# A change to a kernel

A Trainium2 kernel in raw Bass. Each change is traced through the code before it is run; then its result is given, and at the end why.

## The inputs

From the reference program:

~~~python
D_MODEL = 1024
BATCH = 1
SEQ = 256
DEPTH = 2
GRID_W = 64
CTX_LEN = 256
EPS = 1e-6
N_MOD = 6
MLA_HEADS = 4
Q_LORA = 256
KV_LORA = 128
QK_NOPE = 64
QK_ROPE = 32
V_HEAD = 64
MLA_WIDTH = MLA_HEADS * V_HEAD
MLA_SCALE = (QK_NOPE + QK_ROPE) ** -0.5
ROPE_THETA = 10000.0
Q_BLOCK = 128
SC_WIDTH = 256
SC_KERNEL = 3
SSD_HEADS = 8
SSD_HEAD_DIM = 64
SSD_WIDTH = SSD_HEADS * SSD_HEAD_DIM
SSD_GROUPS = 2
SSD_STATE = 64
SSD_CONV = 3
SSD_CHUNK = 128
SSD_GN = SSD_GROUPS * SSD_STATE
SSD_XBC = SSD_WIDTH + 2 * SSD_GN
D_MIX = MLA_WIDTH + SC_WIDTH + SSD_WIDTH
IN_MLA = Q_LORA + KV_LORA + QK_ROPE
IN_SC = 3 * SC_WIDTH
IN_SSD = SSD_WIDTH + SSD_XBC + 2 * SSD_HEADS
D_IN = IN_MLA + IN_SC + IN_SSD
D_FF = 4 * D_MODEL
HEAD_DIM = 64
PLE_DIM = 256
BLOCK = 128
N_MIXERS = 3
LN_EPS = 1e-5
DEEPNORM_ALPHA = (2 * DEPTH) ** 0.25
DEEPNORM_BETA = (8 * DEPTH) ** -0.25
A_GROUPS = ((128, 1), (512, 4), (2048, 16))
A_HEADS = D_MODEL // HEAD_DIM
A_WIDTH = A_HEADS * HEAD_DIM
def setup_inputs(seed=0):
    out = dict(first_inputs(seed))
    for name, value in second_inputs(seed + 1).items():
        if name != "x":
            out[name + "_2"] = value
    return out
def setup_inputs(seed=0):
    import zlib
    import numpy as np
    out = dict(_drawn_inputs(seed))
    spreads = {}
    factors = {'ctx': 4.209,
     'mla_q_norm': 8.0,
     'w_uq': 3.072,
     'mla_kv_norm': 8.0,
     'ssd_conv_b': 8.0,
     'ssd_d': 30.777,
     'b_sinks_2': 8.0,
     'ssd_a_log': 7.032,
     'ssd_dt_bias': 2.987,
     'ssd_norm': 3.229}
    for name, (base, spread) in spreads.items():
        noise = np.random.default_rng([zlib.crc32(name.encode()), seed]).standard_normal(out[name].shape)
        drawn = base * np.exp(spread * noise) if base else spread * noise
        out[name] = jnp.asarray(drawn.astype(out[name].dtype))
    for name, factor in factors.items():
        out[name] = (out[name] * factor).astype(out[name].dtype)
    return out
~~~

## The kernel

This version passes the check below. Parts that the changes do not touch are left out, as marked.

~~~python
import math
import numpy as np
import concourse.bass as bass
from concourse import mybir
F32 = mybir.dt.float32
F32R = mybir.dt.float32r
ALU = mybir.AluOpType
ACT = mybir.ActivationFunctionType
AX = mybir.AxisListType
P = 128
D = 1024
KC = D // P
SEQ = 256
# ... lines 14 to 26 left out
CHUNKS = T // P
# ... lines 28 to 31 left out
HEAD = 64
HEADS = 16
SCALE = HEAD ** -0.5
RAW_SLOTS, HALF_SLOTS = 3, 4
# ... lines 36 to 58 left out
    inv = np.float32(10000.0) ** (-np.arange(0, half, 2, dtype=np.float32) / np.float32(half))
# ... lines 60 to 98 left out
    newest = [None]
    def tick(self, *keys):
        self.n += 1
        Signal.newest[0] = self
        for k in keys:
            self.mine[k] = self.n
        return self.sem, 1
    def at(self, key):
        return self.counts[key] if self.counts is not None else 1
class Waits:
    def __init__(self, engine):
        self.engine, self.reached = engine, {}
    def wait_ge(self, signal, value):
        if value > self.reached.get(signal.name, 0):
            self.reached[signal.name] = value
            self.engine.wait_ge(signal.sem, value)
class Unit:
    def __init__(self, kind, loads, n, key, id, blocks, x, t=None):
        self.kind, self.loads, self.n, self.key, self.id = kind, loads, n, key, id
# ... lines 118 to 120 left out
def build(nc, A, out, counts):
# ... lines 122 to 152 left out
    s_e2 = signal("e2")
# ... lines 154 to 202 left out
    s_mx2 = signal("mx2")
    s_norm_sum = signal("norm_sum")
    s_o2 = signal("o2")
# ... lines 206 to 208 left out
    s_p2 = signal("p2")
# ... lines 210 to 218 left out
    s_parts_y2 = signal("parts_y2")
    s_pj = signal("pj")
    s_pt2 = signal("pt2")
# ... lines 222 to 224 left out
    s_rope2 = signal("rope2")
    s_rs = signal("rs")
    s_s2 = signal("s2")
# ... lines 228 to 244 left out
    s_t2 = signal("t2")
    s_u_out = signal("u_out")
    s_v2 = signal("v2")
# ... lines 248 to 263 left out
    s_y2_hi = signal("y2_hi")
    s_y_copy = signal("y_copy")
    s_ya = signal("ya")
    s_yh = signal("yh")
    s_z2 = signal("z2")
    base = (nc.sbuf_base + 63) // 64 * 64
    end = nc.sbuf_usable_end
    where = {"at": base}
    def at(name, shape, offset, dt=F32):
        return nc.alloc_sbuf_tensor_at(name, shape, dt, offset=offset).ap()
    def size(shape):
        return (int(np.prod(shape[1:])) * 4 + 31) // 32 * 32
    def place(name, shape, dt=F32):
# ... lines 277 to 280 left out
    def region(start, items):
        made = []
        for name, shape, *dt in items:
            made.append(at(name, shape, start, *dt))
            start += size(shape)
        assert start <= end, (items[-1][0], start, end)
        return made, start
    raw = [place(f"raw{i}", [P, 8 * UNIT_COLS]) for i in range(RAW_SLOTS)]
    weights_at = where["at"]
# ... lines 290 to 292 left out
    wlo = [place(f"wlo{i}", [P, HALF], F32R) for i in range(HALF_SLOTS)]
    XT = place("XT", [P, KC, T])
# ... lines 295 to 300 stand in the diff
    last = place("last_sb", [P, 2, P])
    sel_r = at("sel_r", [P, 16, P], where["at"], F32R)
# ... lines 303 to 316 left out
    sinks = place("sinks_sb", [P, HEADS])
    sinks8 = place("sinks8_sb", [P, HEADS])
    eps_c = place("eps_c", [P, 2])
    small = place("small", [P, 64])
# ... lines 321 to 344 left out
    (QC, CK, KR, GC, GB, CV0, CV1), o = region(U0, [("QC", [P, 2, T]), ("CK", [P, T]), ("KR", [P, T]), ("GC", [P, 2, T]), ("GB", [P, 2, T]), ("CV0", [P, T]), ("CV1", [P, T])])
    (XP0, XP1, TP), o = region(o, [("XP0", [P, 2, 258]), ("XP1", [P, 2, 258]), ("TP", [P, 2, 2, 258])])
    (Sin, ST, XTK), o = region(U0, [("Sin", [P, 4, 512]), ("ST", [P, 4, 512]), ("XTK", [P, 4, 640])])
    SQS, RSS = XC[:, 0:4, :], XC[:, 4:6, :]
    CST = at("CST", [P, T], R5 + 10 * size([P, T]), F32R)
    (FH, FL), _ = region(R5, [("FH", [P, KC, T], F32R), ("FL", [P, KC, T], F32R)])
    HX, HXL = (at(n, [P, KC, SEQ], phase(o, 192), F32R) for n, o in (("HX", R3), ("HXL", R3 + size([P, KC, T]))))
    FX, FXL = (at(n, [P, KC, SEQ], phase(o, 192), F32R) for n, o in (("FX", R5), ("FXL", R5 + size([P, KC, T]))))
    (R320, R321, FQ0, FQ1), _ = region(R5 + 2 * size([P, KC, T]), [(n, [P, T]) for n in ("R320", "R321", "FQ0", "FQ1")])
    XP, CV, PR, PT = [XP0, XP1], [CV0, CV1], [[PR0, PR1], [PR2, PR3]], [PT0, PT1]
    MM_, Ce, ec, Bd = [M0, M1], [Ce0, Ce1], [ec0, ec1], [[Bd0, Bd1], [E00, E01], [E10, E11], [M0, M1]]
# ... lines 356 to 363 stand in the diff
    S0 = o
    (AQ0, AQ1, AK0, AK1, AV0, AV1), o = region(o, [(n, [P, 3, 2, SEQ]) for n in ("AQ0", "AQ1", "AK0", "AK1", "AV0", "AV1")])
    (V32, PJ, SQ8, YO0, YO1), _ = region(S0, [("V32", [P, KC, SEQ]), ("PJ", [P, KC, SEQ]), ("SQ8", [P, KC, SEQ])] + [(f"YO{i}", [P, D]) for i in (0, 1)])
    YO = [YO0, YO1]
    SH, RR, YA, AP_, AZ, AQ, AK, AV = [SH0, SH1], [RR0, RR1], [YA0, YA1], [AP0, AP1], [AZ0, AZ1], [AQ0, AQ1], [AK0, AK1], [AV0, AV1]
# ... lines 369 to 375 stand in the diff
    rope_in = nc.alloc_semaphore("rope_in")
    x_in = nc.alloc_semaphore("x_in")
# ... lines 378 to 382 left out
    units, steps = [], []
    def fm(w, rows, col, n, blocks, kind, key, x, t, between=None):
        src = w[rows:rows + D, col:col + n].rearrange("(k p) n -> p k n", p=P)
# ... lines 386 to 394 left out
    def proj_unit(i, part, between=None):
# ... lines 396 to 482 left out
        steps.append(("mod_fuse", l, "g2"))
        steps.append(("post", l, "ffn"))
# ... lines 485 to 497 stand in the diff
            for hq in range(4):
# ... lines 499 to 523 stand in the diff
        proj_unit(i, 1)
        steps.append(("ln", i))
# ... lines 526 to 533 left out
    for n, u in enumerate(split_units):
# ... lines 535 to 539 left out
    mods = [u.key for u in units if u.kind == "mod"]
# ... lines 541 to 549 stand in the diff
    def segs(t):
        return [(s, slice(SEQ * s, SEQ * s + SEQ)) for s in (0, 1) if t[0] <= SEQ * s < t[1]]
# ... lines 552 to 561 left out
    def parts(kind, l, which=None):
# ... lines 563 to 565 left out
    def part(i, kind, l, which, k, t):
        pair, t0 = parts(kind, l, which)
        return pair[i][:, k, t.start - t0:t.stop - t0]
    def hi_part(*where_):
        return part(0, *where_)
    def lo_part(*where_):
        return part(1, *where_)
    def x_parts(u):
        kind = u.x[0]
        if kind in ("h", "y", "f"):
            return parts(kind, *(u.x[1:] if kind == "h" else u.x[1:2]))
# ... lines 577 to 582 stand in the diff
    ctx_block = block.__enter__()
    @ctx_block.sync
    def _(engine):
        sp = Waits(engine)
        def load(dst, src, s):
            nc.sync.dma_start(dst, src).then_inc(s, 16)
        load(ident, A["k_ident"], vec_in)
        for name, (r, m) in VEC2.items():
            src = {"c": A["c"][0], "c_ctx": A["c_ctx"]}.get(name)
            if src is None:
                src = A[name[:4] + "_2"][int(name[-1])]
# ... lines 594 to 600 left out
        def constant_tables():
# ... lines 602 to 611 left out
            nc.sync.dma_start(sinks, A["b_sinks_2"][0].partition_broadcast(P)).then_inc(consts_in, 16)
# ... lines 613 to 615 left out
        for u in units:
# ... lines 617 to 621 left out
            if u.id >= RAW_SLOTS:
                before = units[u.id - RAW_SLOTS]
# ... lines 624 to 627 left out
            for off, width, src in u.loads:
                dst = raw[u.id % RAW_SLOTS][:, off:off + width].rearrange("p (k n) -> p k n", n=u.n)
# ... lines 630 to 644 left out
    def _(engine):
        pe = Waits(engine)
        readers = [()] * 8
        def acquire(b, *read_by):
            for signal, key in readers[b]:
                pe.wait_ge(signal, signal.at(key))
            readers[b] = read_by
            return banks[b]
# ... lines 653 to 767 left out
        def total(summed, key, src, n, ready, ready_key, read_by):
# ... lines 769 to 879 left out
        def ssd_head(l, h):
            cc = range(CHUNKS) if l == 0 else range(2, 4)
# ... lines 882 to 911 left out
        def norm_sum(l, which):
            t = ALL if which == "mix" else t_of(l)
            b = acquire(7, (s_inv, ("n", l, which)))
            for k in range(KC):
                pe.wait_ge(s_sq, s_sq.at(("n", l, which, k)))
                nc.tensor.matmul(b[:, 0:t[1] - t[0]], ones, SQ[k % 2][:, t[0]:t[1]], start=k == 0, stop=k == KC - 1)\
                    .then_inc(*s_norm_sum.tick(("n", l, which, k), *([("n", l, which)] if k == KC - 1 else [])))
# ... lines 919 to 980 stand in the diff
            b = acquire(7, (s_inv, ("ln", i)))
# ... lines 982 to 985 left out
        def p_split(i):
            engine.wait_ge(masks_in, 64)
            b = acquire(6, (s_p_lo, i))
# ... lines 989 to 1001 left out
        for st in steps:
# ... lines 1003 to 1038 left out
                ssd_state(*args)
            elif kind == "ssd_head":
# ... lines 1041 to 1056 stand in the diff
                ln_sum(*args)
            elif kind == "ln":
# ... lines 1059 to 1062 left out
    def _(engine):
        act = Waits(engine)
        f = nc.scalar.activation
        Signal.newest[0] = None
# ... lines 1067 to 1079 left out
        late = []
        def run_late():
            while late:
                late.pop(0)()
                act.wait_ge(*so_far())
        def bank(u, bi):
            act.wait_ge(s_gemm, s_gemm.at(("blk", u.id, bi)))
            return banks[bank_of[(u.id, bi)]]
        def square_y(l, which, m):
# ... lines 1089 to 1095 left out
            f(SQ[m % 2][:, t[0]:t[1]], YM[:, m, t[0]:t[1]], ACT.Square, scale=2 * D ** -0.5).then_inc(*s_sq.tick(("p", l, which, m)))
        xp_turn = [0]
        sh_turn = [0]
        def unit(u):
# ... lines 1100 to 1114 left out
            elif kind == "win":
                l, part = u.key
                if part == "val":
                    return
                for bi, (c0, m) in enumerate(u.blocks):
                    b = bank(u, bi)
                    t = u.t[bi]
                    ps = b[0:m, 0:t[1] - t[0]]
# ... lines 1123 to 1127 left out
                    elif part in ("q", "gc", "gb"):
                        dst = {"q": QC, "gc": GC, "gb": GB}[part]
# ... lines 1130 to 1171 left out
            elif kind in ("aq", "ak") or kind == "bkv":
                for bi in ((0, 1) if kind != "bkv" else (0,)):
                    b = bank(u, bi)
                    key = u.key + ((kind, bi) if kind != "bkv" else ("kb", 0))
                    if sh_turn[0] >= 2:
                        act.wait_ge(s_rope2, s_rope2.at(("n", sh_turn[0] - 2)))
# ... lines 1178 to 1182 left out
                if kind == "bkv":
                    for tt in (0, 1):
                        b = bank(u, 1)
                        b = banks[bank_of[(u.id, 1 + tt)]]
                        src = b[:, 0:P].rearrange("p (h d) -> p h d", h=2)
                        for dup in (0, 1):
                            ins = f(AV[0][:, 0:2, tt, 64 * dup:64 * dup + 64], src, ACT.Copy)
                        ins.then_inc(*s_vb2.tick(tt))
# ... lines 1191 to 1203 stand in the diff
                i, part = u.key
                for n in range(4):
                    if n == 2:
                        splits(u.halves_next)
                    m = 4 * part + n
                    f(PJ[:, m, :], bank(u, n)[:, 0:SEQ], ACT.Copy).then_inc(*s_pj.tick((i, m)))
                splits(u.halves_ahead)
            elif kind == "gate":
                i, j = u.key
                for bi in (0, 1):
# ... lines 1214 to 1216 left out
                    f(SH[m % 2], bank(u, bi)[:, 0:SEQ], ACT.Sigmoid).then_inc(*s_sg.tick(u.key + (bi,)))
                    if i == 0:
                        def part(m=m):
                            act.wait_ge(s_x2_new, s_x2_new.at((0, m)))
                            f(parts2("x2", 1)[0][:, m, :], XT[:, m, SEQ:T], ACT.Copy).then_inc(*s_x2_hi.tick((1, m)))
# ... lines 1222 to 1224 left out
        def rows(i):
            n = VEC_ROWS if i < 2 else VEC2_ROWS
            act.wait_ge(s_init_t, s_init_t.at(("vec", i)))
            f(VT[i][:, 0:n], banks[bank_of[("vec", i)]][:, 0:n], ACT.Copy).then_inc(*s_vt.tick(i))
        def init_x():
            run_late()
            for k in range(KC):
                act.wait_ge(s_init_t, s_init_t.at(("x", k)))
                f(XT[:, k, :], banks[bank_of[("x", k)]], ACT.Copy).then_inc(*s_xt.tick(k))
        def silu_c():
# ... lines 1235 to 1238 left out
            f(cs[:, :, 0:2], cs32.rearrange("p c k -> p k c"), ACT.Copy).then_inc(*s_cs.tick(0))
        def half_root(summed, key, src, dst, eps):
            act.wait_ge(summed, summed.at(key))
            f(dst, src, ACT.Abs_reciprocal_sqrt, bias=eps_c[:, eps:eps + 1]).then_inc(*s_rs.tick(key))
# ... lines 1243 to 1301 left out
        def mla_att(att, i):
# ... lines 1303 to 1310 left out
            if i < len(att):
                nk = T if att[i][2] else SEQ
                for j in (0, 1):
                    act.wait_ge(s_mla_mx, s_mla_mx.at((att[i], j)))
                    c = 8 * (i % 2)
                    f(PR[i % 2][j][:, 0:nk], banks[3 + j][:, 0:nk], ACT.Exp, bias=small[:, c + 2 + j:c + 3 + j], scale=MLA_SCALE,
                      accum_out=small[:, c + 4 + j:c + 5 + j]).then_inc(*s_mla_e.tick((att[i], j)))
# ... lines 1318 to 1337 left out
        def ssd_g(l):
# ... lines 1339 to 1343 left out
            for g in (0, 1):
                act.wait_ge(s_ssd_gt, s_ssd_gt.at((l, g)))
                f(GT[:, g, :], banks[5 + 2 * g], ACT.Copy).then_inc(*s_gt.tick((l, g)))
        def ssd_state(l, c):
            act.wait_ge(s_ssd_st, s_ssd_st.at((l, c, 1)))
            f(ST[:, c, :], banks[3 + c % 2], ACT.Copy).then_inc(*s_st.tick((l, c)))
        def ssd_head(l, h):
            cc = range(CHUNKS) if l == 0 else range(2, 4)
            t0 = cc[0] * P
            if h < SSD_HEADS:
# ... lines 1354 to 1356 left out
                for d in (0, 1):
                    r = slice(64 * d, 64 * d + 64)
                    act.wait_ge(s_ssd_row, s_ssd_row.at((l, h, d)))
                    f(ec[h % 2][r, t0:T], banks[3 + d][r, 0:T - t0], ACT.Exp).then_inc(*s_ecs.tick((l, h, d)))
# ... lines 1361 to 1367 left out
        def ssd_out(l):
# ... lines 1369 to 1371 left out
            for k in range(4):
                f(hi_part("y", l, None, k, sl), YM[:, k, sl], ACT.Copy).then_inc(*s_yh.tick((l, k)))
            for j in range(4):
                act.wait_ge(s_gz, s_gz.at((l, j)))
                f(SQS[:, j, sl], YM[:, 4 + j, sl], ACT.Square, scale=2 * 256 ** -0.5).then_inc(*s_ssd_sq.tick((l, j)))
            for g in (0, 1):
                half_root(s_ssd_sum, ("ssd", l, g), banks[3 + g][:, 0:t[1] - t[0]], RSS[:, g, sl], 0)
        def y_split(l):
            t = t_of(l)
            sl = slice(t[0], t[1])
# ... lines 1382 to 1416 stand in the diff
            act.wait_ge(*so_far())
            if kind == "unit":
# ... lines 1419 to 1433 left out
            elif kind == "consts":
                engine.wait_ge(consts_in, 16 * CONSTS)
                f(sel_r[0:48], sel[0:48], ACT.Copy).then_inc(*s_sel.tick(0))
# ... lines 1437 to 1463 left out
                y_split(*args)
            elif kind == "split2":
# ... lines 1466 to 1479 stand in the diff
                f(PH, banks[6].rearrange("p (k t) -> p k t", k=2), ACT.Copy).then_inc(*s_p_hi.tick(i))
            elif kind == "ln_sum":
                i = args[0]
                act.wait_ge(s_ln_total, s_ln_total.at((i, "mean")))
                f(SH[0], banks[7][:, 0:SEQ], ACT.Copy, scale=1.0 / D).then_inc(*s_ln_stat.tick((i, "mean")))
                for k in range(KC):
                    act.wait_ge(s_ln_d, s_ln_d.at((i, k)))
                    f(SQ8[:, k, :], V32[:, k, :], ACT.Square, scale=2 * D ** -0.5).then_inc(*s_ln_sq.tick((i, k)))
            elif kind == "ln":
# ... lines 1489 to 1491 left out
                for k in range(KC):
                    act.wait_ge(s_ln_v, s_ln_v.at((i, k)))
                    f(parts2("g2", i)[0][:, k, :], V32[:, k, :], ACT.Identity, bias=vec2(f"ln_b{i}", k)).then_inc(*s_g2_hi.tick((i, k)))
                for k in range(KC):
                    f(XT[:, k, SEQ:T], V32[:, k, :], ACT.Identity, bias=vec2(f"ln_b{i}", k)).then_inc(*s_ln_x.tick((i, k)))
            elif kind == "out":
                run_late()
                for j in (0, 1):
                    for half in (0, 1):
                        act.wait_ge(s_out_t, s_out_t.at((j, half)))
                        f(YO[j][:, 512 * half:512 * half + 512], banks[3 + half], ACT.Copy).then_inc(*s_out_rows.tick((j, half)))
    @ctx_block.vector
    def _(engine):
        dve = Waits(engine)
        v = nc.vector
        Signal.newest[0] = None
# ... lines 1508 to 1517 left out
        late = []
        def run_late():
            while late:
                late.pop(0)()
                dve.wait_ge(*so_far())
        def chain(ins):
            ins.then_inc(*s_dve_chain.tick(s_dve_chain.n))
            dve.wait_ge(*so_far())
        def bank(u, bi):
            dve.wait_ge(s_gemm, s_gemm.at(("blk", u.id, bi)))
            return banks[bank_of[(u.id, bi)]]
        def rest(dst, src, hi, ready):
            v.tensor_tensor(dst, src, hi.bitcast(F32), ALU.subtract).then_inc(*ready)
# ... lines 1531 to 1540 left out
        def unit(u):
# ... lines 1542 to 1552 left out
            elif kind == "win":
                l, part = u.key
# ... lines 1555 to 1609 left out
            elif kind in ("aq", "ak", "bkv"):
                for bi in ((0, 1) if kind != "bkv" else (0,)):
                    n = sh_turn[0]
                    b = bank(u, bi)
                    key = u.key + ((kind, bi) if kind != "bkv" else ("kb", 0))
                    i, hq, g = (1, 0, 0) if kind == "bkv" else u.key
# ... lines 1616 to 1618 left out
                    dve.wait_ge(s_cos2, s_cos2.at(key))
# ... lines 1620 to 1626 stand in the diff
                    else:
                        for kv in (0, 1):
                            for dup in (0, 1):
                                r, o = slice(64 * kv, 64 * kv + 64), slice(64 * dup, 64 * dup + 64)
                                ins = v.tensor_tensor(AK[0][o, 0, kv, :], RR[n % 2][r], SH[n % 2][r], ALU.add)
                        ins.then_inc(*s_rope2.tick(key, ("n", n)))
                    sh_turn[0] += 1
            elif kind == "out2":
                i, j = u.key
                for bi in (0, 1):
                    m = 2 * j + bi
                    v.scalar_tensor_tensor(out=V32[:, m, :], in0=XT[:, m, SEQ:T], scalar=ALPHA, in1=bank(u, bi)[:, 0:SEQ],
                                           op0=ALU.mult, op1=ALU.add).then_inc(*s_v32.tick(u.key + (bi,)))
                    def add(i=i, m=m):
# ... lines 1641 to 1650 left out
            elif kind == "gate":
                i, j = u.key
                for bi in (0, 1):
# ... lines 1654 to 1659 left out
                    v.tensor_tensor(XT[:, m, SEQ:T], XT[:, m, SEQ:T], RR[m % 2], ALU.add).then_inc(*s_x2_new.tick((i, m)))
                    if i == 0:
                        def part(m=m):
                            dve.wait_ge(s_x2_hi, s_x2_hi.at((1, m)))
                            dve.wait_ge(s_x2_new, s_x2_new.at((0, m)))
                            hi, lo = parts2("x2", 1)
                            rest(lo[:, m, :], XT[:, m, SEQ:T], hi[:, m, :], s_parts2.tick((1, m)))
                        late.append(part)
        def conv(l, name, j, blocks, src, dst, signal, key, s0=0):
# ... lines 1669 to 1708 left out
        def norm(l, which):
# ... lines 1710 to 1714 left out
            def low(k):
                dve.wait_ge(s_hh, s_hh.at((l, which, k)))
                dve.wait_ge(s_h32, s_h32.at((l, which, k)))
                rest(lo_part("h", l, which, k, sl), H32[k % 2][:, sl], hi_part("h", l, which, k, sl), s_parts.tick((l, which, k)))
# ... lines 1719 to 1818 left out
        def ssd_dt(l):
            dve.wait_ge(s_ssd_a, s_ssd_a.at((l, "dt")))
            ps = banks[5][:, 0:64].rearrange("p (c h) -> p c h", c=4)
# ... lines 1822 to 1886 left out
        def ssd_head(l, h):
            cc = range(CHUNKS) if l == 0 else range(2, 4)
# ... lines 1889 to 1934 left out
        def y_split(l):
            t = t_of(l)
            sl = slice(t[0], t[1])
            dve.wait_ge(s_ssd_yn, s_ssd_yn.at((l, 3)))
# ... lines 1939 to 1992 stand in the diff
            dve.wait_ge(*so_far())
            if kind == "unit":
                unit(args[0])
            elif kind == "silu_c":
                v.memset(cs, 0.0).then_inc(*s_cs_zero.tick(0))
                engine.wait_ge(vec_in, 16 * (1 + len(VEC2)))
                v.tensor_reduce(pick, ident.rearrange("p (q j) -> p j q", q=4)[:, 0:2, :], AX.X, ALU.add).then_inc(*s_pick.tick(0))
# ... lines 2000 to 2007 left out
            elif kind == "consts":
                engine.wait_ge(consts_in, 16 * CONSTS)
                v.tensor_scalar(sinks8, sinks, 1.0 / SCALE, None, ALU.mult).then_inc(*s_sinks8.tick(0))
# ... lines 2011 to 2037 left out
                y_split(*args)
# ... lines 2039 to 2052 stand in the diff
                v.tensor_tensor(PL_, banks[6].rearrange("p (k t) -> p k t", k=2), PH.bitcast(F32), ALU.subtract)\
                    .then_inc(*s_p_lo.tick(i))
            elif kind == "ln_sum":
                i = args[0]
                run_late()
# ... lines 2058 to 2060 left out
            elif kind == "ln":
# ... lines 2062 to 2064 left out
                hi, lo = parts2("g2", i)
# ... lines 2066 to 2076 left out
    def _(engine):
        pool = Waits(engine)
        Signal.newest[0] = None
# ... lines 2080 to 2082 left out
        nc.gpsimd.memset(small, 0.0).then_inc(*s_ones.tick(1))
        for l in range(LAYERS):
            for name, (r, m) in VEC.items():
                src = A[name][l]
                if name in ("sc_conv_w", "ssd_conv_w"):
                    src = src.rearrange("a (b p) -> (a b) p", p=P)
                else:
                    src = src.rearrange("(a p) -> a p", p=P)
                nc.gpsimd.dma_start(vrow[r:r + m, l, :], src).then_inc(rows_in, 16)
        for st in steps:
# ... lines 2093 to 2166 left out
def kernel(**inputs):
# ... lines 2168 to 2172 left out
    def program(counts):
        nc = _bacc.Bacc("TRN2", target_bir_lowering=False, num_devices=1)
        arrays, A = {}, {}
        for name in _INS:
            a = _np.ascontiguousarray(inputs[name])
            arrays[f"in_{name}_dram"] = a
            A[name] = nc.dram_tensor(f"in_{name}_dram", a.shape, _mybir.dt.from_np(a.dtype), kind="ExternalInput").ap()
        for name, a in tables.items():
            arrays[f"k_{name}_dram"] = a
            A["k_" + name] = nc.dram_tensor(f"k_{name}_dram", a.shape, _mybir.dt.from_np(a.dtype), kind="ExternalInput").ap()
# ... lines 2183 to 2188 left out
~~~

## The check

Each version is built for the chip and then run in the instruction-level simulator with its race detector on. The run must end, and the outputs must be finite and agree with the reference within bounds. A version can fail by a data race, a semaphore race, a deadlock, NaN or inf, wrong values, a read of memory that it has not written, or a refusal by the build. The simulator fills memory that was never written with NaN and refuses most reads of bytes that still belong to an earlier tile.

## Change 1, to the kernel above

~~~diff
--- before.py
+++ after.py
@@ -295,6 +295,7 @@
     ident = place("ident_sb", [P, P])
     ones = place("ones_sb", [P, P])
     rope = place("rope_sb", [P, 2, SEQ])
+    APT = at("APT", [P, 2, 1152], where["at"])
     axial = place("axial_sb", [P, 2, SEQ])
     tri = place("tri_sb", [P, 2, P])
     tri_neg = place("tri_neg_sb", [P, 2, P])
@@ -356,8 +357,7 @@
     XN, H32, SQ, R32, FQ = [XN0, XN1, XN2, XN3], [H320, H321], [SQ0, SQ1], [R320, R321], [FQ0, FQ1]
     (HA, LA_, YH, YL), o = region(phase(R3, 192), [("HA", [P, KC, SEQ], F32R), ("LA2", [P, KC, SEQ], F32R), ("YH", [P, KC, SEQ], F32R), ("YL", [P, KC, SEQ], F32R)])
     (mask_a, mask_b, ptok), o = region(o, [("mask_a_sb", [P, 1152]), ("mask_b_sb", [P, 384]), ("ptok", [P, 2, LAYERS, 256])])
-    (SH0, SH1, RR0, RR1, YA0, YA1, A0), o = region(o, [(n, [P, SEQ]) for n in ("SH0", "SH1", "RR0", "RR1")] + [("YA0", [P, 2, SEQ]), ("YA1", [P, 2, SEQ]), ("APT", [P, 1152])])
-    APT = A0
+    (SH0, SH1, RR0, RR1, YA0, YA1, A0), o = region(o, [(n, [P, SEQ]) for n in ("SH0", "SH1", "RR0", "RR1")] + [("YA0", [P, 2, SEQ]), ("YA1", [P, 2, SEQ]), ("spare", [P, 1152])])
     (PH, PL_), _ = region(o, [("PH", [P, 2, SEQ], F32R), ("PLo", [P, 2, SEQ], F32R)])
     (AP0, AP1), o = region(o, [("AP0", [P, 1152]), ("AP1", [P, 1152])])
     (AZ0, AZ1), o = region(o, [("AZ0", [P, 2, SEQ]), ("AZ1", [P, 2, SEQ])])
@@ -369,7 +369,8 @@
     banks = [nc.alloc_psum_tensor(f"bank{i}", [P, 512], F32).ap() for i in range(4)]
     wide = nc.alloc_psum_tensor("bank45", [P, 1024], F32).ap()
     banks += [wide[:, 0:512], wide[:, 512:1024]]
-    banks += [nc.alloc_psum_tensor(f"bank{i}", [P, 512], F32).ap() for i in (6, 7)]
+    wide_odd = nc.alloc_psum_tensor("bank67", [P, 1024], F32).ap()
+    banks += [wide_odd[:, 0:512], wide_odd[:, 512:1024]]
     bank_of = {}
     raw_in = [nc.alloc_semaphore(f"raw_in{i}") for i in range(RAW_SLOTS)]
     consts_in = nc.alloc_semaphore("consts_in")
@@ -485,13 +486,31 @@
     seq2 = [(0, SEQ)] * 2
     steps.append(("split2", 0))
     aw = A["a_w_in_2"][0]
-    heads = []
-    def att2_step():
-        n = len(heads)
-        i = n // (HEADS + 2)
-        h = n % (HEADS + 2)
-        heads.append(n)
-        steps.append(("att2", *((i, h - lag) if 0 <= h - lag < HEADS else None for lag in range(3))))
+    PAIRS = HEADS // 2
+    a_slots = {}
+    for p, at_units in enumerate(((10, 11, 13, 14), (14, 15, 17, 18), (20, 21, 23, 24), (24, 25, 27, 28),
+                                  (30, 31, 32, 33), (33, 34, 35, 36), (36, 37, 38, 40), (39, 40, 41, 42))):
+        for kind, n in zip(("att2_first", "att2_second", "att2_turn", "att2_pv"), at_units):
+            a_slots.setdefault(n, []).append((kind, (0, p)))
+    def a_step(n):
+        for kind in ("att2_pv", "att2_turn", "att2_first", "att2_second"):
+            for st in a_slots.get(n, []):
+                if st[0] == kind:
+                    steps.append(st)
+    def a_tail():
+        a_step(41)
+        a_step(42)
+    b_turn = [0]
+    def b_step():
+        p = b_turn[0]
+        b_turn[0] += 1
+        if p >= 2:
+            steps.append(("att2_pv", (1, p - 2)))
+        if 1 <= p <= PAIRS:
+            steps.append(("att2_turn", (1, p - 1)))
+        if p < PAIRS:
+            steps.append(("att2_first", (1, p)))
+            steps.append(("att2_second", (1, p)))
     for i in range(LAYERS):
         x = ("x2", i)
         if i == 0:
@@ -499,25 +518,19 @@
                 us = [(3 * g * D + off + 256 * hq, "a" + what, g) for g in range(3) for what, off in (("q", 0), ("k", D))]
                 us += [(9 * D + 256 * hq, "az", 0)] + [(3 * g * D + 2 * D + 256 * hq, "av", g) for g in range(3)]
                 for n, (col, kind, g) in enumerate(us):
+                    a_step(10 * hq + n)
                     fm(aw, 0, col, 256, two, kind, (i, hq, g), x, seq2)
-                    if hq > 0 and n < 4 or hq == 3 and n >= 7:
-                        att2_step()
-            att2_step()
-            att2_step()
+            a_step(40)
         else:
             src = A["b_w_in_2"][0]
             fm(src, 0, D, 256, [(0, P), (P, P)], "bkv", (i, 0), x, seq2)
             for n, (kind, hq) in enumerate((("aq", 0), ("az", 0), ("aq", 1), ("az", 1), ("aq", 2), ("az", 2), ("aq", 3), ("az", 3))):
                 fm(src, 0, 256 * hq + (D + 256 if kind == "az" else 0), 256, two, kind, (i, hq, 0), x, seq2,
-                   att2_step if n >= 1 else None)
-                if n >= 1:
-                    att2_step()
-            att2_step()
-            att2_step()
-            att2_step()
+                   b_step if n == 7 else None)
+                b_step()
         for j in range(4):
             fm(A["a_w_out_2" if i == 0 else "b_w_out_2"][0], 0, 256 * j, 256, two, "out2", (i, j), ("y2", i), seq2,
-               att2_step if j == 0 else None)
+               (a_tail if i == 0 else b_step) if j == 0 else None)
         steps.append(("p_split", i))
         steps.append(("ln_sum", i))
         proj_unit(i, 0)
@@ -541,9 +554,6 @@
     mod_no = {key: n for n, key in enumerate(mods)}
     last_win = {u.key[0]: u.id for u in units if u.kind == "win"}
     mla_last = {l: (l, MLA_HEADS - 1, 1) for l in range(LAYERS)}
-    all_heads = [st[1] for st in steps if st[0] == "att2" and st[1]]
-    before_head = dict(zip(all_heads, [None] + all_heads[:-1]))
-    before_head[None] = None
     mod_step = {st[1].key: n for n, st in enumerate(steps) if st[0] == "unit" and st[1].kind == "mod"}
     def half_size(u):
         return 2 * u.n if u.kind == "proj" else 4 * u.n
@@ -577,6 +587,14 @@
         if kind == "p2":
             return (PH, PL_), 0
         return parts2(kind, u.x[1]), 0
+    def att_p(ip, e):
+        i, p = ip
+        return AP_[e] if i == 0 else AP_[e][:, 384 * (p % 2):384 * (p % 2) + 384]
+    def att_pt(ip, e):
+        i, p = ip
+        return APT[:, e, :] if i == 0 else APT[:, e, 384 * (p % 2):384 * (p % 2) + 384]
+    def att_col(ip, what, e=0, part=0):
+        return 16 + 20 * (ip[1] % 2) + 4 * what + 2 * e + part
     def parts2(kind, i):
         return (HA, LA_) if (kind == "y2") == (i == 1) else (YH, YL)
     block = nc.Block()
@@ -919,62 +937,79 @@
         def post(l, which):
             t = t_of(l)
             total(s_norm_sum, ("p", l, which), ACC[:, t[0]:t[1]], t[1] - t[0], s_acc, ("p", l, which, KC - 1), (s_inv, ("p", l, which)))
-        def att2(ih):
-            i, h = ih
+        def att2_scores(ip, part):
+            i, p = ip
             G = 3 if i == 0 else 1
-            buf, hl = (h // 4) % 2, h % 4
-            blk, r = hl // 2, slice(64 * (hl % 2), 64 * (hl % 2) + 64)
+            buf, blk = (p // 2) % 2, p % 2
             q = AQ[buf]
-            b0 = acquire(3, (s_mx2, (ih, 0)))
-            acquire(4, (s_mx2, (ih, 1)))
-            acquire(5, (s_mx2, (ih, 1)))
+            if i == 0 and part == 0:
+                dst = [acquire(3 + 3 * e, (s_mx2, (ip, part, e))) for e in (0, 1)]
+            elif i == 0:
+                for b in range(4, 8):
+                    acquire(b, (s_mx2, (ip, part, b // 6)))
+                dst = [wide, wide_odd]
+            elif part == 0:
+                dst = [acquire(3 + 3 * e, (s_mx2, (ip, 1, e))) for e in (0, 1)]
+            else:
+                dst = [banks[3][:, P:], banks[6][:, P:]]
+            n = P if part == 0 else SEQ
             for g in range(G):
-                pe.wait_ge(s_rope2, s_rope2.at((i, h // 4, g, "aq", blk)))
-                if i == 0:
-                    pe.wait_ge(s_rope2, s_rope2.at((i, h // 4, g, "ak", blk)))
-                    k_ = AK[buf][r, g, blk, :]
-                else:
-                    pe.wait_ge(s_rope2, s_rope2.at((1, 0, "kb", 0)))
-                    k_ = AK[0][r, 0, h // 8, :]
-                nc.tensor.matmul(b0[:, g * P:(g + 1) * P], q[r, g, blk, 0:P], k_[:, 0:P], start=True, stop=True)
-                ins = nc.tensor.matmul(wide[:, g * SEQ:(g + 1) * SEQ], q[r, g, blk, P:SEQ], k_, start=True, stop=True)
-            ins.then_inc(*s_s2.tick(ih))
-        def att2_turn(ih, batches):
-            i, h = ih
+                pe.wait_ge(s_rope2, s_rope2.at((i, p // 2, g, "aq", blk)))
+                pe.wait_ge(s_rope2, s_rope2.at((i, p // 2, g, "ak", blk) if i == 0 else (1, 0, "kb", 0)))
+                for e in (0, 1):
+                    r = slice(64 * e, 64 * e + 64)
+                    k_ = AK[buf][r, g, blk, :] if i == 0 else AK[0][r, 0, p // 4, :]
+                    ins = nc.tensor.matmul(dst[e][:, g * n:(g + 1) * n], q[r, g, blk, part * P:part * P + P], k_[:, 0:n],
+                                           start=True, stop=True)
+            ins.then_inc(*s_s2.tick((ip, part)))
+        def att2_turn(ip):
+            i, p = ip
             G = 3 if i == 0 else 1
-            p_ = AP_[h % 2]
-            pe.wait_ge(s_p2, s_p2.at((ih, 1)))
+            pe.wait_ge(s_p2, s_p2.at(ip))
             dst = []
             for g in range(G):
                 dst += [(g * SEQ, g * P), (g * SEQ + P, G * P + g * SEQ)]
             for g in range(G):
                 dst += [(G * SEQ + g * P, G * P + g * SEQ + P)]
-            for n in batches:
-                b = acquire(6 if n % 2 == 0 else 7, (s_pt2, (ih, n)))
-                for o, src in dst:
-                    if o // 512 == n:
-                        ins = nc.tensor.transpose(b[:, o % 512:o % 512 + P], p_[:, src:src + P], ident)
-                ins.then_inc(*s_t2.tick((ih, n)))
-        def att2_pv(ih):
-            i, h = ih
+            for n in range(3 if i == 0 else 1):
+                for e in (0, 1):
+                    if i == 1:
+                        b = acquire(4 + 3 * e, (s_pt2, (ip, 0, e)))
+                    elif n < 2:
+                        b = acquire(3 + 3 * e + n, (s_pt2, (ip, n, e)))
+                    elif e == 0:
+                        b = acquire(5, (s_pt2, (ip, 2, 0)))
+                    for o, src in dst:
+                        if o // 512 == n:
+                            to = o % 512 + (P * e if n == 2 else 0)
+                            ins = nc.tensor.transpose(b[:, to:to + P], att_p(ip, e)[:, src:src + P], ident)
+                    if n < 2:
+                        ins.then_inc(*s_t2.tick((ip, n, e)))
+            if i == 0:
+                ins.then_inc(*s_t2.tick((ip, 2, 0)))
+        def att2_pv(ip):
+            i, p = ip
             G = 3 if i == 0 else 1
-            buf, hl = (h // 4) % 2, h % 4
-            blk = hl // 2
-            pe.wait_ge(s_pt2, s_pt2.at((ih, (G * 384 - 1) // 512)))
-            b = acquire(7, (s_ya, ih))
+            buf, blk = (p // 2) % 2, p % 2
+            b = acquire(5, (s_ya, ip))
+            for e in (0, 1):
+                pe.wait_ge(s_pt2, s_pt2.at((ip, 2, 0) if i == 0 else (ip, 0, e)))
             if i == 0:
                 for g in range(G):
-                    pe.wait_ge(s_v2, s_v2.at((i, h // 4, g, 0)))
-                    pe.wait_ge(s_v2, s_v2.at((i, h // 4, g, 1)))
+                    pe.wait_ge(s_v2, s_v2.at((i, p // 2, g, 0)))
+                    pe.wait_ge(s_v2, s_v2.at((i, p // 2, g, 1)))
             else:
                 pe.wait_ge(s_vb2, s_vb2.at(1))
-            def v(g, kt):
-                return AV[buf][:, g, kt, blk * P:blk * P + P] if i == 0 else AV[0][:, h // 8, kt, 0:P]
+            def v(g, kt, e):
+                return AV[buf][:, g, kt, blk * P + 64 * e:blk * P + 64 * e + 64] if i == 0 else AV[0][:, p // 4, kt, 64 * e:64 * e + 64]
             for g in range(G):
-                nc.tensor.matmul(b[:, 0:SEQ], v(g, 0), APT[:, g * SEQ:(g + 1) * SEQ], start=g == 0, stop=False)
+                for e in (0, 1):
+                    nc.tensor.matmul(b[64 * e:64 * e + 64, 0:SEQ], v(g, 0, e), att_pt(ip, e)[:, g * SEQ:(g + 1) * SEQ], start=g == 0, stop=False)
             for g in range(G):
-                ins = nc.tensor.matmul(b[:, P:SEQ], v(g, 1), APT[:, G * SEQ + g * P:G * SEQ + (g + 1) * P], start=False, stop=g == G - 1)
-            ins.then_inc(*s_o2.tick(ih))
+                for e in (0, 1):
+                    ins = nc.tensor.matmul(b[64 * e:64 * e + 64, P:SEQ], v(g, 1, e), att_pt(ip, e)[:, G * SEQ + g * P:G * SEQ + (g + 1) * P],
+                                           start=False, stop=g == G - 1)
+            ins.then_inc(*s_o2.tick(ip))
         def ln_sum(i):
             total(s_ln_total, (i, "mean"), RR[0], SEQ, s_ln_acc, (i, "mean"), (s_ln_stat, (i, "mean")))
         def ln(i):
@@ -1041,16 +1076,14 @@
                 ssd_head(*args)
             elif kind == "ssd_out":
                 ssd_out(*args)
-            elif kind == "att2":
-                newest, next_, oldest = args
-                if oldest:
-                    att2_pv(oldest)
-                if next_:
-                    att2_turn(next_, (0,))
-                if newest:
-                    att2(newest)
-                if next_ and next_[0] == 0:
-                    att2_turn(next_, (1, 2))
+            elif kind == "att2_first":
+                att2_scores(*args, 0)
+            elif kind == "att2_second":
+                att2_scores(*args, 1)
+            elif kind == "att2_turn":
+                att2_turn(*args)
+            elif kind == "att2_pv":
+                att2_pv(*args)
             elif kind == "p_split":
                 p_split(*args)
             elif kind == "ln_sum":
@@ -1191,13 +1224,13 @@
             elif kind == "av":
                 i, hq, g = u.key
                 if hq >= 2:
-                    act.wait_ge(s_o2, s_o2.at((i, 4 * (hq - 2) + 3)))
+                    act.wait_ge(s_o2, s_o2.at((i, 2 * (hq - 2) + 1)))
                 for bi in (0, 1):
                     f(AV[hq % 2][:, g, bi, :], bank(u, bi)[:, 0:256], ACT.Copy).then_inc(*s_v2.tick(u.key + (bi,)))
             elif kind == "az":
                 i, hq, g = u.key
                 if hq >= 2:
-                    act.wait_ge(s_ya, s_ya.at((i, 4 * (hq - 2) + 3)))
+                    act.wait_ge(s_ya, s_ya.at((i, 2 * (hq - 2) + 1)))
                 for bi in (0, 1):
                     f(AZ[hq % 2][:, bi, :], bank(u, bi)[:, 0:SEQ], ACT.Silu).then_inc(*s_z2.tick(u.key + (bi,)))
             elif kind == "proj":
@@ -1382,35 +1415,41 @@
             for k in range(4, KC):
                 act.wait_ge(s_ssd_yn, s_ssd_yn.at((l, k - 4)))
                 f(hi_part("y", l, None, k, sl), YM[:, k, sl], ACT.Copy).then_inc(*s_yh.tick((l, k)))
-        def att2(ih):
-            i, h = ih
+        def att2_exp(ip, part):
+            i, p = ip
             G = 3 if i == 0 else 1
-            c = 16 + 16 * (h % 2)
-            p_ = AP_[h % 2]
-            for j, (a, n) in enumerate(((0, G * P), (G * P, G * SEQ))):
-                act.wait_ge(s_mx2, s_mx2.at((ih, 2 + j)))
-                f(p_[:, a:a + n], p_[:, a:a + n], ACT.Exp, bias=small[:, c + 2 + j:c + 3 + j], scale=SCALE,
-                  accum_out=small[:, c + 4 + j:c + 5 + j]).then_inc(*s_e2.tick((ih, j)))
+            a, n = (0, G * P) if part == 0 else (G * P, G * SEQ)
+            act.wait_ge(s_mx2, s_mx2.at((ip, "neg", part)))
+            for e in (0, 1):
+                neg, total = att_col(ip, 1, e, part), att_col(ip, 2, e, part)
+                p_ = att_p(ip, e)
+                f(p_[:, a:a + n], p_[:, a:a + n], ACT.Exp, bias=small[:, neg:neg + 1], scale=SCALE,
+                  accum_out=small[:, total:total + 1]).then_inc(*s_e2.tick((ip, part, e)))
                 if i == 1:
-                    f(small[:, c + 8 + j:c + 9 + j], sinks[:, h:h + 1], ACT.Exp, bias=small[:, c + 2 + j:c + 3 + j])\
-                        .then_inc(*s_e2.tick((ih, j), (ih, "sink", j)))
-        def att2_turn(ih):
-            i, h = ih
-            G = 3 if i == 0 else 1
-            prev = before_head[ih]
-            if prev:
-                act.wait_ge(s_o2, s_o2.at(prev))
-            for n in range((G * 384 + 511) // 512):
-                w = min(512, G * 384 - 512 * n)
-                act.wait_ge(s_t2, s_t2.at((ih, n)))
-                f(APT[:, 512 * n:512 * n + w], banks[6 if n % 2 == 0 else 7][:, 0:w], ACT.Copy).then_inc(*s_pt2.tick((ih, n)))
-        def att2_y(ih):
-            i, h = ih
-            if h % 4 == 3:
-                act.wait_ge(s_ya, s_ya.at(ih))
-                for b in (0, 1):
-                    k = 2 * (h // 4) + b
-                    f(parts2("y2", i)[0][:, k, :], YA[(h // 4) % 2][:, b, :], ACT.Copy).then_inc(*s_y2_hi.tick((i, k)))
+                    sink = att_col(ip, 4, e, part)
+                    f(small[:, sink:sink + 1], sinks[:, 2 * p + e:2 * p + e + 1], ACT.Exp, bias=small[:, neg:neg + 1])\
+                        .then_inc(*s_e2.tick((ip, part, e)))
+        def att2_turn(ip):
+            i, p = ip
+            if p >= (1 if i == 0 else 2):
+                act.wait_ge(s_o2, s_o2.at((i, p - 1 if i == 0 else p - 2)))
+            elif i == 1:
+                act.wait_ge(s_o2, s_o2.at((0, PAIRS - 1)))
+            if i == 0:
+                for n in (0, 1):
+                    for e in (0, 1):
+                        act.wait_ge(s_t2, s_t2.at((ip, n, e)))
+                        f(APT[:, e, 512 * n:512 * n + 512], banks[3 + 3 * e + n], ACT.Copy).then_inc(*s_pt2.tick((ip, n, e)))
+                act.wait_ge(s_t2, s_t2.at((ip, 2, 0)))
+                f(APT[:, :, 1024:1152], banks[5][:, 0:SEQ].rearrange("p (e q) -> p e q", e=2), ACT.Copy).then_inc(*s_pt2.tick((ip, 2, 0)))
+            else:
+                for e in (0, 1):
+                    act.wait_ge(s_t2, s_t2.at((ip, 0, e)))
+                    f(att_pt(ip, e), banks[4 + 3 * e][:, 0:384], ACT.Copy).then_inc(*s_pt2.tick((ip, 0, e)))
+        def att2_y(ip):
+            i, p = ip
+            act.wait_ge(s_ya, s_ya.at(ip))
+            f(parts2("y2", i)[0][:, p, :], YA[(p // 2) % 2][:, p % 2, :], ACT.Copy).then_inc(*s_y2_hi.tick(ip))
         act.wait_ge(s_ones, s_ones.at(1))
         for st in steps:
             kind, args = st[0], st[1:]
@@ -1466,14 +1505,14 @@
                 for k in range(KC):
                     act.wait_ge(s_x_new, s_x_new.at((1, "ffn", k)))
                     f(HA[:, k, :], XT[:, k, SEQ:T], ACT.Copy).then_inc(*s_x2_hi.tick((0, k)))
-            elif kind == "att2":
-                newest, next_, oldest = args
-                if next_:
-                    att2_turn(next_)
-                if newest:
-                    att2(newest)
-                if oldest:
-                    att2_y(oldest)
+            elif kind == "att2_first":
+                att2_exp(*args, 0)
+            elif kind == "att2_second":
+                att2_exp(*args, 1)
+            elif kind == "att2_turn":
+                att2_turn(*args)
+            elif kind == "att2_pv":
+                att2_y(*args)
             elif kind == "p_split":
                 i = args[0]
                 act.wait_ge(s_p_t, s_p_t.at(i))
@@ -1620,7 +1659,7 @@
                     dve.wait_ge(s_sin2, s_sin2.at(n))
                     if kind != "bkv":
                         if hq >= 2:
-                            dve.wait_ge(s_s2, s_s2.at((i, 4 * (hq - 2) + 3)))
+                            dve.wait_ge(s_s2, s_s2.at(((i, 2 * (hq - 2) + 1), 1)))
                         dst = (AQ if kind == "aq" else AK)[hq % 2]
                         v.tensor_tensor(dst[:, g, bi, :], RR[n % 2], SH[n % 2], ALU.add)\
                             .then_inc(*s_rope2.tick(key, ("n", n)))
@@ -1939,54 +1978,68 @@
             for k in range(4, KC):
                 dve.wait_ge(s_yh, s_yh.at((l, k)))
                 rest(lo_part("y", l, None, k, sl), YM[:, k, sl], hi_part("y", l, None, k, sl), s_parts_y.tick((l, k)))
-        def att2(ih):
-            i, h = ih
+        def att2_max(ip, part):
+            i, p = ip
             G = 3 if i == 0 else 1
-            c = 16 + 16 * (h % 2)
-            p_ = AP_[h % 2]
+            a, n = (0, G * P) if part == 0 else (G * P, G * SEQ)
             mask = mask_a if i == 0 else mask_b
-            if ih == (0, 0):
+            if ip == (0, 0):
                 engine.wait_ge(masks_in, 64)
-            dve.wait_ge(s_s2, s_s2.at(ih))
-            if before_head[before_head[ih]]:
-                before = before_head[before_head[ih]]
-                dve.wait_ge(s_t2, s_t2.at((before, 2 if before[0] == 0 else 0)))
-            parts = ((0, G * P, banks[3]), (G * P, G * SEQ, wide))
-            for j, (a, n, ps) in enumerate(parts):
-                v.tensor_tensor_reduce(out=p_[:, a:a + n], in0=ps[:, 0:n], in1=mask[:, a:a + n], scale=1.0, scalar=-3e38,
-                                       op0=ALU.add, op1=ALU.max, accum_out=small[:, c + j:c + j + 1])\
-                    .then_inc(*s_mx2.tick((ih, j)))
-            dve.wait_ge(s_mx2, s_mx2.at((ih, 1)))
+            dve.wait_ge(s_s2, s_s2.at((ip, part)))
+            if part == 0 and p >= (1 if i == 0 else 2):
+                dve.wait_ge(s_t2, s_t2.at(((i, p - 1), 2, 0) if i == 0 else ((i, p - 2), 0, 1)))
+            for e in (0, 1):
+                if i == 0:
+                    src = banks[3 + 3 * e] if part == 0 else (wide, wide_odd)[e]
+                else:
+                    src = banks[3 + 3 * e][:, part * P:]
+                c = att_col(ip, 0, e, part)
+                v.tensor_tensor_reduce(out=att_p(ip, e)[:, a:a + n], in0=src[:, 0:n], in1=mask[:, a:a + n], scale=1.0, scalar=-3e38,
+                                       op0=ALU.add, op1=ALU.max, accum_out=small[:, c:c + 1]).then_inc(*s_mx2.tick((ip, part, e)))
+            dve.wait_ge(s_mx2, s_mx2.at((ip, part, 1)))
+            c, neg = att_col(ip, 0), att_col(ip, 1)
+            if i == 0:
+                v.tensor_scalar(small[:, neg:neg + 4].rearrange("p (e t) -> p t e", t=2)[:, part, :],
+                                small[:, c:c + 4].rearrange("p (e t) -> p t e", t=2)[:, part, :], -SCALE, None, ALU.mult)\
+                    .then_inc(*s_mx2.tick((ip, "neg", part)))
+            elif part == 1:
+                for e in (0, 1):
+                    cc = slice(c + 2 * e, c + 2 * e + 2)
+                    ins = v.tensor_scalar(small[:, cc], small[:, cc], sinks8[:, 2 * p + e:2 * p + e + 1], None, ALU.max)
+                chain(ins)
+                v.tensor_scalar(small[:, neg:neg + 4], small[:, c:c + 4], -SCALE, None, ALU.mult)\
+                    .then_inc(*s_mx2.tick((ip, "neg", 0), (ip, "neg", 1)))
+            if part == 1:
+                late.append(lambda: att2_scale(ip))
+        def att2_scale(ip):
+            i, p = ip
+            G = 3 if i == 0 else 1
+            dve.wait_ge(s_e2, s_e2.at((ip, 1, 1)))
+            total, inv, sink = (att_col(ip, w) for w in (2, 3, 4))
             if i == 1:
-                chain(v.tensor_scalar(small[:, c:c + 2], small[:, c:c + 2], sinks8[:, h:h + 1], None, ALU.max))
-            v.tensor_scalar(small[:, c + 2:c + 4], small[:, c:c + 2], -SCALE, None, ALU.mult)\
-                .then_inc(*s_mx2.tick((ih, 2), (ih, 3)))
-            dve.wait_ge(s_e2, s_e2.at((ih, 1)))
-            if i == 1:
-                chain(v.tensor_tensor(small[:, c + 4:c + 6], small[:, c + 4:c + 6], small[:, c + 8:c + 10], ALU.add))
-            chain(v.reciprocal(small[:, c + 6:c + 8], small[:, c + 4:c + 6]))
-            for j, (a, n, ps) in enumerate(parts):
-                v.tensor_scalar(p_[:, a:a + n], p_[:, a:a + n], small[:, c + 6 + j:c + 7 + j], None, ALU.mult)\
-                    .then_inc(*s_p2.tick((ih, j)))
-        def att2_y(ih):
-            i, h = ih
-            blk = (h % 4) // 2
-            r = slice(64 * (h % 2), 64 * (h % 2) + 64)
-            buf = (h // 4) % 2
-            dve.wait_ge(s_o2, s_o2.at(ih))
-            dve.wait_ge(s_z2, s_z2.at((i, h // 4, 0, blk)))
-            if h % 4 == 0 and h >= 8:
-                dve.wait_ge(s_y2_hi, s_y2_hi.at((i, 2 * (h // 4 - 2) + 1)))
-            v.tensor_tensor(YA[buf][r, blk, :], banks[7][r, 0:SEQ], AZ[buf][r, blk, :], ALU.mult).then_inc(*s_ya.tick(ih))
-        def att2_y_low(ih):
-            i, h = ih
-            if h % 4 == 3:
-                buf = (h // 4) % 2
+                chain(v.tensor_tensor(small[:, total:total + 4], small[:, total:total + 4], small[:, sink:sink + 4], ALU.add))
+            chain(v.reciprocal(small[:, inv:inv + 4], small[:, total:total + 4]))
+            for e in (0, 1):
+                p_ = att_p(ip, e)
+                for part, (a, n) in enumerate(((0, G * P), (G * P, G * SEQ))):
+                    c = att_col(ip, 3, e, part)
+                    ins = v.tensor_scalar(p_[:, a:a + n], p_[:, a:a + n], small[:, c:c + 1], None, ALU.mult)
+            ins.then_inc(*s_p2.tick(ip))
+        def att2_y(ip):
+            i, p = ip
+            buf, blk = (p // 2) % 2, p % 2
+            dve.wait_ge(s_o2, s_o2.at(ip))
+            dve.wait_ge(s_z2, s_z2.at((i, p // 2, 0, blk)))
+            if p >= 4:
+                dve.wait_ge(s_y2_hi, s_y2_hi.at((i, p - 4)))
+            elif i == 1:
+                dve.wait_ge(s_y2_hi, s_y2_hi.at((0, p + 4)))
+            v.tensor_tensor(YA[buf][:, blk, :], banks[5][:, 0:SEQ], AZ[buf][:, blk, :], ALU.mult).then_inc(*s_ya.tick(ip))
+            def low():
                 hi, lo = parts2("y2", i)
-                for b in (0, 1):
-                    k = 2 * (h // 4) + b
-                    dve.wait_ge(s_y2_hi, s_y2_hi.at((i, k)))
-                    rest(lo[:, k, :], YA[buf][:, b, :], hi[:, k, :], s_parts_y2.tick((i, k)))
+                dve.wait_ge(s_y2_hi, s_y2_hi.at(ip))
+                rest(lo[:, p, :], YA[buf][:, blk, :], hi[:, p, :], s_parts_y2.tick(ip))
+            late.append(low)
         dve.wait_ge(s_ones, s_ones.at(1))
         for at_step, st in enumerate(steps):
             kind, args = st[0], st[1:]
@@ -2039,14 +2092,14 @@
             elif kind == "split2":
                 for k in (KC - 2, KC - 1):
                     split2(k)
-            elif kind == "att2":
-                newest, next_, oldest = args
-                if oldest:
-                    att2_y(oldest)
-                if newest:
-                    att2(newest)
-                if oldest:
-                    att2_y_low(oldest)
+            elif kind == "att2_first":
+                att2_max(*args, 0)
+            elif kind == "att2_second":
+                att2_max(*args, 1)
+            elif kind == "att2_turn":
+                run_late()
+            elif kind == "att2_pv":
+                att2_y(*args)
             elif kind == "p_split":
                 i = args[0]
                 dve.wait_ge(s_p_hi, s_p_hi.at(i))
~~~

### Trace

1. Hunks in order.
 - `APT` becomes `[P, 2, 1152]` at `where["at"]`, with no advance, just before `axial`. The old APT bytes become `spare`.
 - Banks 6 and 7 come from one tensor, `wide_odd`.
 - The step list changes from heads (lags 0 to 2) to pairs: `att2_first`, `att2_second`, `att2_turn`, `att2_pv`.
 - `before_head` goes. `att_p`, `att_pt` and `att_col` arrive.
 - PE: scores for two heads into banks 3/6 and 4-7, transposes into 3, 4, 6, 7 and 5, PV into bank 5.
 - ACT: exp per part, copies to APT, `s_y2_hi` per pair, new keys for AV/AZ reuse.
 - DVE: max per part, scaling moved to `late`, one YA product per pair, new key for AQ/AK reuse.

2. Does the APT overlay hit live data? It takes 2·1152·4 = 9216 bytes over `axial` (2048), `tri` (1024), `tri_neg` (1024), `last` (1024) and 4096 bytes more. `sel_r` (8192) starts at that last point. `ident`, `ones` and `rope` lie before it and survive. The tables other than `axial` are loaded by `constant_tables` and, by their names, all belong to the first mixers. The lines reading `axial` and those placing lines 303 to 316 are left out, so nothing against it is printed.

3. Small columns: `att_col` peaks at 16 + 20 + 16 + 2 + 1 = 55, under 64. MLA's printed columns stay below 16. Parity reuse: pair p+2 rewrites columns after `att2_scale(p)`, which waited for `s_e2.at((ip, 1, 1))`. This closes.

4. Layer 0 schedule. Units 0-9 are hq 0, and pair 0 starts at 10. Pair 2 starts at 20 and pair 4 at 30. Pair 6 needs hq 3 q/k, units 30-35; its first is at 36, before that unit. Its pv is at 40, after av units 37-39. Pair 7 runs at 39, 40, 41, 42, the last two by `a_tail`. Reuse: unit 20 waits for `((0,1),1)`, issued at 15; unit 30 for `((0,3),1)`, at 25; av unit 37 for `(0,3)`, pv at 28. Every producer is earlier.

5. Layer 1: `b_step` runs 8 times after units, once between at n=7, once in out2: 10 = PAIRS + 2. Pair 6 follows aq hq 3 (n=6). Pair 7 is the between call. pv(6) falls at p=8, after az hq 3. aq hq 2 (n=4) waits for pair 1, issued after n=1. No cycle.

6. Can DVE's `late` deadlock out2? `low` for pair 7 feeds `s_parts_y2`, which the out2 GEMM needs. The call that empties `late` before a unit's bank wait is in left-out lines. The gate code already queues `s_parts2.tick((1, m))` in the same list ahead of the bkv GEMM, so a drain before the bank wait is already required there. No fault is shown.

7. Layer 0 banks. Part 0: `acquire(3 + 3 * e` gives 3 and 6. Part 1 acquires 4-7; bank 6's recorded reader is `(ip, 0, 1)`, so PE waits for DVE's part-0 read before writing `wide_odd`. Scores of 768 columns cross the bank edge exactly at column 512. Row tiles e=0 and e=1 write different banks. Turn: n=0 takes 3, 6; n=1 takes 4, 7; n=2 puts both heads in bank 5 at columns 0 and 128, ticked once after e=1. PV writes bank 5 partitions 0-63 and 64-127, separate quadrants, so each `start` clears its own bits. Ordered throughout.

8. Layer 0 AP and APT. Pair p's part 0 waits for `s_t2.at(((i, p - 1), 2, 0)`, the last transpose of both heads. ACT's APT copies wait for `s_o2` of p-1: turn 6 at 38, pv 5 at 36. For layer 1, halves of 384 alternate with waits on p-2, and pair 0 waits for `(0, PAIRS - 1)`. YA reuse waits for `s_y2_hi` of p-4 or `(0, p + 4)`. All covered.

9. Vector read-after-write: accumulators are waited by `s_mx2.at((ip, part, 1))`, sinks max by `chain`, reciprocal by `chain`. Covered.

10. Layer 1 banks. Part 0 acquires 3 and 6, recording reader `(ip, 1, e)`, and writes columns 0-127. It ticks `s_s2 (ip, 0)`. Part 1 has `dst = [banks[3][:, P:], banks[6][:, P:]]` with no acquire, so it writes columns 128-383 of the same banks. `b_step` appends first and second back to back. Does PE wait for DVE between them? The only waits in that branch are `s_rope2`, already met by part 0.

11. Meanwhile DVE in `att2_max(ip, 0)` waits, of this pair's score ticks, only for `s_s2.at((ip, part))` with part 0, then reads `banks[3][:, 0:128]` and later `banks[6][:, 0:128]`. Pair (1, 0): PE issues its part-0 matmuls, increments, then goes straight to 256-column fp32 matmuls into bank 3, all 128 partitions. DVE's read of bank 3 begins on that increment. Nothing orders it against PE's writes, and the same happens with bank 6, for all eight pairs.

12. The bytes are disjoint, so does that save it? The Trainium skill's PSUM page says two engines on one bank and quadrant at once collide even at disjoint columns, and that guarding must go by bank × quadrant. Here all four quadrants coincide. The old code had a single `s_s2` tick after both score parts, so this overlap did not exist. In layer 0 the `acquire` of bank 6 closes it; in layer 1 no line does.

13. Other places are legal: PV outputs start at partitions 0 and 64, `wide_odd` spans two banks as `wide` does, and GpSimd gets no PSUM operand in the diff.

14. Ranking: the unordered PE write and DVE read in banks 3 and 6 of layer 1 is the one fault the printed lines establish. Values would otherwise come out right, so a detector that compared only bytes would let it through. The forecast is a PSUM bank conflict at layer 1's first pair; the residual doubts are that granularity and the unseen users of the overlaid tables.

Verdict before the run: it fails with a data race (chance of passing: 37 in 100).

### Result

The version failed with a data race.

~~~text
PsumBankConflict: PSUM bank conflict (core 0): DVE READ(bank3) and the earlier PE WRITE(bank3) both use PSUM bank 3, partitions 0-31, and nothing orders them: the earlier instruction is PE instruction #8301 and engine DVE is only synchronized with PE instructions through #8300.
Prior Instruction I-10251 :  PE Matmult out=[dt.float32@bank3_set+128:[[512, 128], [1, 256]]] in=[dt.float32@AK0_201_set:[[1536, 64], [1, 256]], dt.float32@AQ0_199_set+128:[[1536, 64], [1, 128]]] start_tensor_calc=True stop_tensor_calc=True tile_size=(64, 128) tile_position=(0, 0) 
Current Instruction I-18859 : DVE TENSOR_TENSOR_REDUCE_ADD_MAX wait:S[s2]>=17 out=[dt.float32@AP0_195_set:[[1152, 128], [1, 128]], dt.float32@small_92_set+16:[[64, 128], [1, 1]]] in=[dt.float32@bank3_set:[[512, 128], [1, 128]], dt.float32@mask_b_sb_184_set:[[384, 128], [1, 128]], -300000000000000000000000000000000000000, 1] isa_opcode=174 verify=True op_name=TENSOR_TENSOR_REDUCE_ADD_MAX rd1_en=True subdim=0 shape=CustomDveShape.TTSS imm2=0.0 row=1 perf_max=0 stateful=False 
~~~

## Trying a fix

Steps 10 to 12 found this fault. The PE write at `bank3_set+128` is part 1; the DVE read, released by `S[s2]>=17`, is part 0 of pair (1, 0). A repair can order them; in layer 1 DVE should wait for part 1's tick, which also covers bank 6.

~~~diff
--- before.py
+++ after.py
@@ -1986,5 +1986,5 @@
             if ip == (0, 0):
                 engine.wait_ge(masks_in, 64)
-            dve.wait_ge(s_s2, s_s2.at((ip, part)))
+            dve.wait_ge(s_s2, s_s2.at((ip, part if i == 0 else 1)))
             if part == 0 and p >= (1 if i == 0 else 2):
                 dve.wait_ge(s_t2, s_t2.at(((i, p - 1), 2, 0) if i == 0 else ((i, p - 2), 0, 1)))
~~~

In layer 1 both DVE reads now follow every score matmul of the pair, and the next pair's `acquire` already waits for part 1's readers. PE issues part 1 without waiting for DVE, so the later wait closes no cycle. Layer 0 keeps its waits. The remaining risk is a fault in layer 1 or the tail that the first hid, or wrong values from the APT overlay over left-out placements; both seem less likely than a pass. Chance of passing: 83 in 100.

The patched version passed the check.

The run confirms that waiting for part 1's tick closes the conflict and that neither a deadlock nor a second fault follows in the simulator. The patch cures the fault: in layer 1 the part-0 reads follow all of the pair's score writes to banks 3 and 6. "PE issues part 1 without waiting for DVE" is loose: part 1 has `s_rope2` waits on DVE, already met by part 0. The doubt over the `APT` overlay rested on left-out placements. Nothing here was run on a chip.

## Why change 1 failed

The deciding rule, from the message and the Trainium skill's PSUM page, goes by bank and partition quadrant, so disjoint columns do not help. By that page a chip could be harmed where the write and the read meet in time: `PSUM_COLLISION`, with colliding reads mostly returning wrong data. The first kernel ticked `s_s2` once per head, after all its score matmuls, and DVE waited for that tick before reading either part.

The trace in hindsight. The forecast was right. Steps 10 to 12 decided it, and they hold. The result settles step 14's doubt about the detector: it reports disjoint columns of one bank. Bank 6 has the same pattern, and so do the later pairs; the message names only bank 3 at tick 17. Step 2 (the tables under `APT` and `sel_r`) and step 6 (where `late` is emptied) rested on left-out lines; the patched version keeps both, and its pass clears them in the simulator only.

To carry over. When one group of matmuls with a single semaphore tick is split into parts with their own ticks, check whether two parts share a PSUM bank and quadrant: the reader of the first part then needs an order against the second part's writes, even at disjoint columns.
